# A change to a kernel

A Trainium2 kernel in Tile. Each change is traced through the code before it is run; then its result is given, and at the end why.

## The inputs

From the reference program:

~~~python
D_MODEL = 1024
BATCH = 1
SEQ = 1024
DEPTH = 1
CTX_LEN = 256
GRID_W = 64
D_MIX = D_MODEL
DN_HEAD_DIM = 128
DN_WIDTH = D_MIX // 2
DN_HEADS = DN_WIDTH // DN_HEAD_DIM
DN_CHUNK = 64
RG_WIDTH = D_MIX - DN_WIDTH
RG_BLOCKS = 8
RG_BLOCK_DIM = RG_WIDTH // RG_BLOCKS
RG_C = 8.0
CONV_K = 4
CONV_PAD_L = 2
N_GROUPS = 4
EXPERTS_PER_GROUP = 8
N_EXPERTS = N_GROUPS * EXPERTS_PER_GROUP
TOP_K = 2
D_EXPERT = D_MODEL // 4
DEEP_ALPHA = (2 * DEPTH) ** 0.25
DEEP_BETA = (8 * DEPTH) ** -0.25
LN_EPS = 1e-5
NORM_EPS = 1e-6
SPLITS = (3 * DN_WIDTH, 4 * DN_WIDTH, 4 * DN_WIDTH + 2 * DN_HEADS, 4 * DN_WIDTH + 4 * DN_HEADS,
          4 * DN_WIDTH + 4 * DN_HEADS + RG_WIDTH)
D_IN = 4 * DN_WIDTH + 4 * DN_HEADS + 2 * RG_WIDTH
kernel_name = "hybrid_deltanet_rglru_hmoe_dit"
_first_inputs = setup_inputs
_narrow_inputs = setup_inputs
~~~

The reference program's inputs, by name, type and shape:

~~~text
x: float32 [1, 1024, 1024]
c: float32 [1, 1024]
ctx: float32 [1, 256, 1024]
c_ctx: float32 [1024]
w_ada: float32 [1, 1024, 6144]
b_ada: float32 [1, 6144]
w_in: float32 [1, 1024, 3088]
conv_qkv_w: float32 [1, 4, 1536]
dn_a_log: float32 [1, 2, 4]
dn_dt_bias: float32 [1, 2, 4]
dn_onorm_w: float32 [1, 128]
rg_conv_w: float32 [1, 4, 512]
rg_conv_b: float32 [1, 512]
rg_wa: float32 [1, 2, 8, 64, 64]
rg_ba: float32 [1, 2, 512]
rg_wi: float32 [1, 2, 8, 64, 64]
rg_bi: float32 [1, 2, 512]
rg_lambda: float32 [1, 2, 512]
w_out: float32 [1, 1024, 1024]
ln_g: float32 [1, 2, 1024]
ln_b: float32 [1, 2, 1024]
router_wg: float32 [1, 1024, 4]
router_bg: float32 [1, 4]
router_we: float32 [1, 1024, 32]
router_be: float32 [1, 32]
w_e_gate: float32 [1, 32, 1024, 256]
w_e_up: float32 [1, 32, 1024, 256]
w_e_down: float32 [1, 32, 256, 1024]
~~~

## The kernel

This version passes the check below. Parts that the changes do not touch are left out, as marked.

~~~python
from contextlib import ExitStack
import numpy as np
import concourse.bass as bass
import concourse.tile as tile
from concourse import mybir
from concourse.masks import make_identity
from concourse._compat import with_exitstack
F32 = mybir.dt.float32
F32R = mybir.dt.float32r
I32 = mybir.dt.int32
AF = mybir.ActivationFunctionType
ALU = mybir.AluOpType
AX = mybir.AxisListType
PSUM = bass.MemoryType.PSUM
DRAM = bass.MemoryType.DRAM
P = 128
D = 1024
KT = D // P
NL = 1024
# ... lines 20 to 28 left out
def plan():
    blocks, runs = [], {}
    for b, pieces in enumerate(SHAPE):
# ... lines 32 to 42 left out
    for r in range(32):
        (base, s1), (base2, n2) = (runs[r] + [[runs[r][0][0] + runs[r][0][1], 0]])[:2]
        assert len(runs[r]) <= 2
        ranks.append((base, s1, base2 - s1 - base, s1 + n2))
    several = [b for b, p in enumerate(blocks) if len(p) > 1]
    assert several == list(range(several[0], len(blocks)))
    only = np.full((4, len(several), 128), 8192, dtype=np.float32)
    for j, b in enumerate(several):
        for i, (r, o, n) in enumerate(blocks[b]):
            only[i, j, o:o + n] = 0
    return blocks, ranks, several[0], np.ascontiguousarray(only.transpose(2, 0, 1).reshape(128, -1))
BLOCKS, RANKS, ONE, ONLY = plan()
NBLK = len(BLOCKS)
GROUPS = (0, 2), (2, 4), (6, 2)
PRI = 200
# ... lines 58 to 62 left out
XB, YH = 3, 12
WDVE, RY = (0, 1, 2, 3), 1
SQA, ORP, ZP, YLP = set(range(6, 8)), set(range(0, 8)), set(range(0, 8)), set(range(4, 8))
# ... lines 66 to 72 stand in the diff
         router_wg, router_bg, router_we, router_be, w_up, w_down, ranks, only, out):
    nc = tc.nc
    cst = ctx.enter_context(tc.tile_pool(name="cst", bufs=1))
    cas = ExitStack()
    ca = cas.enter_context(tc.tile_pool(name="ca", bufs=1))
    psx = [None, None, 0, 0]
    def psum_phase(nm, nj):
        if psx[0]:
            psx[0].close()
        psx[0] = ExitStack()
        psx[1] = psx[0].enter_context(tc.tile_pool(name=f"ps{nm}{nj}", bufs=1, space=PSUM, reuse_waits="tile"))
# ... lines 84 to 86 left out
    hp = hps.enter_context(tc.tile_pool(name="hp", bufs=1, side="right"))
    early = ExitStack()
    sb = early.enter_context(tc.tile_pool(name="early", bufs=1))
    def pm():
        return psx[1].tile([P, 512], F32, name="pm", tag="pm", bufs=psx[2])
# ... lines 92 to 94 left out
    def small(shape, name):
        return little[0].tile(shape, F32, name=name, tag=name, bufs=little[1])
    def rsqrt(o, v, n, add=0.0, kind=""):
# ... lines 98 to 112 left out
    half = cst.tile([P, 4], F32, name="half")
    nc.gpsimd.memset(half, -0.5)
    def rsqrt_pool(o, v, mul, add, kind=""):
# ... lines 116 to 122 left out
        nc.gpsimd.tensor_tensor(o, u, half[:, 0:n], op=ALU.pow)
# ... lines 124 to 127 left out
    def paired(t, t0, n):
        if t0 < 1024:
            v = t[:, 0:NL].rearrange("p (a r c) -> p a r c", r=4, c=64)
            return [v[:, :, 0:4:3, :] if t0 == 0 else v[:, ::-1, 2:0:-1, :]]
        v = t[:, NL:NT].rearrange("p (r c) -> p r c", c=64)
        return [v[:, 0:4:3, :], v[:, 2:0:-1, :]]
    ident = cst.tile([P, P], F32, name="ident")
    make_identity(nc, ident)
    sel32 = ca.tile([P, 32], F32, name="sel32")
    nc.vector.tensor_reduce(sel32, ident.rearrange("p (g r) -> p r g", r=32), axis=AX.X, op=ALU.add)
# ... lines 138 to 140 left out
    nc.sync.dma_start(cc[0:8, :], c[0].rearrange("(k p) -> k p", p=P))
    nc.sync.dma_start(cc[8:16, :], c_ctx.rearrange("(k p) -> k p", p=P))
    xt = {}
# ... lines 144 to 149 stand in the diff
    cT = ca.tile([P, KT, 32], F32, name="cT")
    nc.vector.memset(cT, 0.0)
    nc.vector.tensor_copy(cT[:, :, 0:2], p0[:, 0:16].rearrange("p (s k) -> p k s", s=2))
    w_ada_v = w_ada[0].rearrange("(k p) n -> p k n", p=P)
    ada = []
    def ada_rows(n):
        w = sb.tile([P, KT, 512], F32, name="wada", tag="wada", bufs=2)
        ada.append(nc.sync.dma_start(w, w_ada_v[:, :, n * 512:(n + 1) * 512]))
        if n == 0:
            for t in (8, 9):
                xt[t] = sb.tile([P, D], F32, name="xt", tag="xt", bufs=6)
                nc.sync.dma_start(xt[t], ctx_in[0, (t - 8) * P:(t - 7) * P, :])
        pr = pm()
        for k in range(KT):
            g = k % 4
            nc.tensor.matmul(pr[32 * g:32 * g + 32, :], cT[:, k, :], w[:, k, :], start=k < 4, stop=k >= 4)
        r = sb.tile([P, 512], F32, name="rows", tag="rows", bufs=2)
        nc.vector.tensor_copy(r, pr)
# ... lines 168 to 170 left out
    nc.tensor.transpose(p0[:, 16:64], br, ident[0:48, 0:48])
# ... lines 172 to 189 left out
    GT = (256, 512, 512)
    hhi = [hp.tile([P, KT, n], F32R, name=f"hhi{i}") for i, n in enumerate(GT)]
    hlo = [hp.tile([P, KT, n], F32R, name=f"hlo{i}") for i, n in enumerate(GT)]
# ... lines 193 to 197 left out
    for tiles in ((8, 9), (0, 1), (2, 3), (4, 5), (6, 7)):
        mv = sb.tile([P, 2, 2], F32, name="mv", tag="mv", bufs=3)
        for j in range(2):
            st = sb.tile([P, 2, 6], F32, name="st", tag="st", bufs=3)
# ... lines 202 to 218 left out
    for gi, (tiles, t0) in enumerate((((8, 9), 1024), ((0, 1, 2, 3), 0), ((4, 5, 6, 7), 512))):
# ... lines 220 to 223 left out
        for k in range(KT):
            pt = pm()
# ... lines 226 to 315 left out
    early.close()
    wps = ExitStack()
    wp = wps.enter_context(tc.tile_pool(name="wp", bufs=1, side="right"))
    main = ExitStack()
    sb = main.enter_context(tc.tile_pool(name="main", bufs=1))
    def g5(tag, n=NT, bufs=1):
        return sb.tile([P, n], F32, name=tag, tag=tag, bufs=bufs)
    w_in_v = w_in[0].rearrange("(k p) n -> p k n", p=P)
    unit = [0]
    def split_w(src, kk, n):
        raw = wp.tile([P, kk, n], F32, name="wraw", tag="wraw", bufs=PA["WRB"])
        s = nc.sync.dma_start(raw, src)
        if len(ada) < ADAN:
            ada.append(later(s, lastx if RAWX else ada[3]))
        hi = wp.tile([P, kk, n], F32R, name="whi", tag="whi", bufs=2)
        lo = wp.tile([P, kk, n], F32R, name="wlo", tag="wlo", bufs=2)
        i = unit[0]
        unit[0] += 1
        (nc.vector.tensor_copy if i in PA["HIV"] else nc.scalar.copy)(hi, raw)
        (nc.vector if i in PA["LOV"] else nc.gpsimd).tensor_tensor(lo, raw, hi.bitcast(F32), op=ALU.subtract)
        return hi, lo
# ... lines 337 to 349 stand in the diff
        pr = p.rearrange("p (r l) -> p r l", l=L)
        yr = yy.rearrange("p (r l) -> p r l", l=L)
        if bias is None:
            (nc.vector.tensor_scalar_mul if unit[0] in PA["C1V"] else nc.scalar.mul)(yr, pr, w(2))
        else:
            if unit[0] in PA["C1V"]:
                nc.vector.tensor_scalar(yr, pr, w(2), bias, op0=ALU.mult, op1=ALU.add)
            else:
                nc.scalar.activation(yr, pr, AF.Identity, bias=bias, scale=w(2))
        for j in (1, 0, 3):
            s = j - 2
            if s < 0:
                yo, xi = yr[:, :, -s:L], pr[:, :, 0:L + s]
            else:
                yo, xi = yr[:, :, 0:L - s], pr[:, :, s:L]
            nc.vector.scalar_tensor_tensor(yo, xi, w(j), yo, op0=ALU.mult, op1=ALU.add)
    def act_paired(dst, src, t0, n, func):
        d = paired(dst, t0, n)
        if t0 < 1024:
            nc.scalar.activation(d[0], src.rearrange("p (a b c) -> p a b c", b=2, c=64), func)
        else:
            for i in range(2):
                nc.scalar.activation(d[i], src[:, i * P:(i + 1) * P].rearrange("p (b c) -> p b c", c=64), func)
    dsc = ctx.enter_context(tc.tile_pool(name="dsc", bufs=1, space=DRAM))
# ... lines 374 to 395 left out
    done = set()
# ... lines 397 to 404 left out
        while name not in done:
            advance()
    tiles = {}
    def prep_a(h):
        kT = tiles[h, "k"]
        pss = pm()
        sq = g5("t5", bufs=2)
# ... lines 412 to 418 left out
        def tok(src, name):
            dst = g5("t5", bufs=2)
            for m0, m1 in ((0, 4), (4, 8), (8, 10)):
                pt = pm()
# ... lines 423 to 444 left out
        for d in range(2):
# ... lines 446 to 451 left out
            s_ = b if d else inu
# ... lines 453 to 475 left out
        if PA["PSS"]:
            pss = pm()
        sq = g5("t5", bufs=2)
# ... lines 479 to 505 left out
    def prep_b(h, At, bn0, inu):
# ... lines 507 to 542 left out
        ys = []
        for d in range(2):
            py = pm()
# ... lines 546 to 591 left out
    def ada_late():
        for n in range(8):
            pr = pj()
# ... lines 595 to 638 left out
        for gi, src in enumerate((rg_wa, rg_wi)):
# ... lines 640 to 689 left out
    def rg_out(j):
# ... lines 691 to 705 left out
        done.add(f"Y{j}")
        nc.sync.dma_start(yd[:, j, :], y)
    def z_gate(h):
        b_ = PA["ZB"][h]
        need(dict(q="A3", v="A3", a="B2", s="B3")[b_])
        zT = dict(q=lambda: g5("qT", NL), v=lambda: g5("vT")[:, 0:NL], a=lambda: g5("A", bufs=2)[:, 0:NL], s=lambda: g5("s4", NL, 2))[b_]()
# ... lines 712 to 715 left out
    side = ada_late()
    rest_ = [dict(x=rg, z=z_gate, g=rg_out)[c_[0]](int(c_[1])) for c_ in PA["ORD"].split()]
    nu_ = 0
    for w in [head(h) for h in range(4)] + rest_:
        for _ in w:
            nu_ += 1
            for _ in range(PA["ADV2"] if "B2" in done else PA["ADV1"]):
                advance()
            if nu_ > PA["A0"]:
                for _ in range(PA["PER"]):
# ... lines 726 to 731 stand in the diff
    cas.close()
    psx[0].close()
# ... lines 734 to 739 stand in the diff
    wo = ctx.enter_context(tc.tile_pool(name="wo", bufs=1, reuse_waits="tile"))
    fin = ExitStack()
    sb = fin.enter_context(tc.tile_pool(name="fin", bufs=1))
    def iota(name, w, pattern, base, cm, shape=None):
# ... lines 744 to 757 left out
    NONE = float(4 * NL)
    valw = rc.tile([P, 2, 2, 8], F32, name="valw")
    vi = rc.tile([P, 16], I32, name="vi")
    nc.gpsimd.iota(vi, pattern=[[0, 2], [-P, 8]], base=P * 7 - 4 * NL, channel_multiplier=1)
    nc.gpsimd.tensor_copy(valw[:, 0].rearrange("p k s -> p (k s)"), vi)
    rbias = rc.tile([P, 36], F32, name="rbias")
# ... lines 764 to 767 left out
    onl = rc.tile([P, 4, NBLK - ONE], F32, name="onl")
    nc.scalar.dma_start(onl, only.rearrange("p (i b) -> p i b", i=4))
    nc.gpsimd.tensor_scalar(onl, onl, NONE, None, op0=ALU.add)
    p1 = [ps.tile([P, 2, 2, P], F32, name=f"p1_{i}") for i in range(2)]
    p2 = ps.tile([P, 4, P], F32, name="p2")
    p3 = [ps.tile([P, 4, P], F32, name=f"p3_{d}") for d in range(2)]
    more = [ps, 0]
    def pf(use=None):
        if use == 2:
            return more[0].tile([P, 512], F32, name="pu", tag="pu", bufs=1 if more[0] is ps else 2)
        more[1] += 1
        i = more[1] % 2 if use is None else use
        return pfp.tile([P, 512], F32, name="pf", tag=f"pf{i}")
    def fetch(p, context=False):
        slot = 2 - p if context else p % 3
        w = 512 if context else 768
        t = sc.tile([P, 4, w], F32, name=f"st{slot}", tag=f"st{slot}")
        for h in range(4):
            nc.sync.dma_start(t[:, h, :], (spillc if context else spill)[h][:, p, :])
        return t
    def bcast(src, name):
# ... lines 789 to 799 stand in the diff
    def prepare():
        g1 = sb.tile([P, D], F32, name="g1", tag="h2", bufs=B_H2)
        nc.sync.dma_start(g1, md[:, 0:D].to_broadcast([P, D]))
        for i, k in enumerate((4, 5, 6, 7, 0, 1, 2, 3)):
            raw = sb.tile([P, D], F32, name="wor", tag="x1", bufs=XB)
            nc.sync.dma_start(raw, w_out[0, k * P:(k + 1) * P, :])
# ... lines 806 to 813 stand in the diff
        w["r"] = sb.tile([P, KT, 36], F32, name="wr")
        nc.sync.dma_start(w["r"][:, :, 0:4], router_wg[0].rearrange("(k p) g -> p k g", p=P))
        nc.sync.dma_start(w["r"][:, :, 4:36], router_we[0].rearrange("(k p) e -> p k e", p=P))
# ... lines 817 to 822 left out
        shb = sb.tile([P, KT, P], F32, name="shb", tag="hT", bufs=B_HT)
        nc.vector.tensor_copy(shb, mod2[:, 0, :, None].to_broadcast([P, KT, P]))
        yield 2
        pt = pf(2)
        for k in range(KT):
            nc.tensor.matmul(pt[:, 64:100], shb[:, k, :], w["r"][:, k, :], start=k == 0, stop=k == KT - 1)
        nc.vector.tensor_tensor(rbias, rbias, pt[:, 64:100], op=ALU.add)
        nc.vector.tensor_tensor(w["r"], w["r"], mod2[:, 1, :, None].to_broadcast([P, KT, 36]), op=ALU.mult)
    onw = cst.tile([P, 1], F32, name="onw")
# ... lines 832 to 843 stand in the diff
            nc.vector.scalar_tensor_tensor(x1[:, cs], x1[:, cs], a, pw, op0=ALU.mult, op1=ALU.add, **more_)
    def rest():
        for p in range(7, -1, -1):
            ts_ = slice(p * P, (p + 1) * P)
            yr = sb.tile([P, 4, P], F32, name="yr", tag="z", bufs=B_Z)
            nc.sync.dma_start(yr, yd[:, :, ts_])
            x1 = sb.tile([P, D], F32, name="x1", tag="x1", bufs=XB)
            for b in range(2):
                c0 = 64 * (p if (p + b) % 2 == 0 else 15 - p)
                nc.sync.dma_start(x1[64 * b:64 * b + 64, :], x[0, c0:c0 + 64, :])
            yh = sb.tile([P, 4, P], F32R, name="yh", tag="yh", bufs=B_Y)
            yl = sb.tile([P, 4, P], F32R, name="yl", tag="yl", bufs=B_Y)
            nc.scalar.copy(yh, yr)
            nc.gpsimd.tensor_tensor(yl, yr, yh.bitcast(F32), op=ALU.subtract)
            yield 2
            yield from project(yh, yl, 1, x1, ALPHA)
            nc.scalar.dma_start(xd[ts_, :], x1)
            yield RY
    def finish(p):
        ts_ = slice(p * P, (p + 1) * P)
        yh = sb.tile([P, 4, P], F32R, name="yh", tag="yh", bufs=B_Y)
        yl = sb.tile([P, 4, P], F32R, name="yl", tag="yl", bufs=B_Y)
        z = sb.tile([P, 4, P], F32, name="z", tag="z", bufs=B_Z)
        nc.sync.dma_start(z, zd[:, :, ts_])
        x1 = sb.tile([P, D], F32, name="x1", tag="x1", bufs=XB)
        nc.sync.dma_start(x1, xd[ts_, :])
        o = o_[p]
        sq = sb.tile([P, 4, P], F32, name="sq", tag="sq", bufs=B_SQ)
        ms, rq = small([P, 4], "ms"), small([P, 4], "rq")
        if p in SQA:
            for h in range(4):
                nc.scalar.activation(sq[:, h, :], o[:, h, :], AF.Square, accum_out=ms[:, h:h + 1])
        else:
            nc.scalar.activation(sq, o, AF.Square)
            nc.vector.tensor_reduce(ms, sq, axis=AX.X, op=ALU.add)
# ... lines 879 to 881 left out
        pt = pf(1)
        for h in range(4):
            nc.tensor.transpose(pt[:, h * P:(h + 1) * P], o[:, h, :], ident)
        if p in ZP:
            nc.scalar.activation(sq, pt.rearrange("p (h f) -> p h f", f=P), AF.Identity, scale=onw)
            nc.gpsimd.tensor_tensor(z, z, sq, op=ALU.mult)
        else:
            nc.vector.scalar_tensor_tensor(z, pt.rearrange("p (h f) -> p h f", f=P), onw, z, op0=ALU.mult, op1=ALU.mult)
        nc.scalar.copy(yh, z)
        (nc.gpsimd if p in YLP else nc.vector).tensor_tensor(yl, z, yh.bitcast(F32), op=ALU.subtract)
        yield 2
        sums = small([P, 3], "sums")
        yield from project(yh, yl, 0, x1, 1.0, sums)
        h2 = sb.tile([P, D], F32, name="h2", tag="h2", bufs=B_H2)
        nm = small([P, 1], "nmx")
        nc.gpsimd.tensor_scalar(nm, sums[:, 0:1], sums[:, 1:2], -1.0 / D, op0=ALU.add, op1=ALU.mult)
# ... lines 898 to 905 stand in the diff
        rs = stds(x1, nm, h2, ALPHA * ALPHA * LN_EPS, "h")
        nb = small([P, 1], "nb2")
        nc.gpsimd.tensor_tensor(nb, nm, rs, op=ALU.mult)
        nc.scalar.activation(h2, x1, AF.Identity, bias=nb, scale=rs)
        nc.scalar.dma_start(h2d[ts_, :], h2)
        normed.add(p)
        yield YH
        hT = sb.tile([P, KT, P], F32, name="hT", tag="hT", bufs=B_HT)
        for b in range(2):
            pt = pf(2)
            for k in range(4):
                nc.tensor.transpose(pt[:, k * P:(k + 1) * P], h2[:, (4 * b + k) * P:(4 * b + k + 1) * P], ident)
            nc.scalar.copy(hT[:, 4 * b:4 * b + 4, :], pt.rearrange("p (k f) -> p k f", f=P))
            yield 1
        pr = pf(2)
        for k in range(KT):
# ... lines 922 to 928 stand in the diff
        nc.scalar.activation(t, v, AF.Square, bias=nm, accum_out=var)
        rsqrt_pool(rs, var, 1.0 / D, eps, kind)
        return rs
# ... lines 932 to 939 stand in the diff
                    with tc.high_priority(a[2]):
                        a[1] = clock[0] + (next(a[0]) or 1)
                except StopIteration:
                    active.remove(a)
    S = [None] * 4
    st = {}
    for q in ((1, 0), (1, 1), (0, 0), (0, 1), (0, 2)):
        st[q] = fetch(q[1], q[0])
        if q == (1, 1):
            start(prepare())
            tick()
    def scan_step(step):
        first, last = step == 0, step == 19
        lat = step >= 4
        t = step - 4 if lat else step
# ... lines 955 to 957 left out
        s_ = st[not lat, p]
        hf = [slice(64 * ((t + d) % 2), 64 * ((t + d) % 2) + 64) for d in range(2)]
        ab = t % 2
        part = lambda h, name, c0, n=64: s_[:, h, OFF[name] + c0:OFF[name] + c0 + n]
# ... lines 962 to 989 left out
        for i, hh in enumerate(pairs):
# ... lines 991 to 996 left out
            if lat:
                for j, h in enumerate(hh):
                    nc.scalar.mul(vn[:, h, :], p1[i][:, j, 1, :], scol[:, h, 0, ab, m:m + 1])
            yield
        if not last:
            for i, hh in enumerate(pairs):
# ... lines 1003 to 1015 left out
        if lat:
            for i, hh in enumerate(pairs):
                for j, h in enumerate(hh):
                    for d in range(2):
# ... lines 1020 to 1041 stand in the diff
        return rt.tile(shape, dt, name=name, tag=name, bufs=bufs)
    O = T_([P, 2, 8, 4, 8], "O")
    Of = O.rearrange("p k m g e -> p k m (g e)")
    OO = T_([P, 8, 32], "OO")
    pos = T_([P, 8, 32], "pos")
    load = T_([P, 32], "load")
    first, places = [], []
# ... lines 1049 to 1055 stand in the diff
        V.tensor_reduce(mx, v, axis=AX.X, op=ALU.max)
        k = T_([P, nt, n], name + "k")
        V.tensor_tensor(k, v, mx[:, :, None].to_broadcast([P, nt, n]), op=ALU.is_ge)
        V.tensor_tensor(k, k, down8[:, None, 0:n].to_broadcast([P, nt, n]), op=ALU.mult)
        km = T_([P, nt], name + "km")
        V.tensor_reduce(km, k, axis=AX.X, op=ALU.max)
        V.tensor_tensor(k, k, km[:, :, None].to_broadcast([P, nt, n]), op=ALU.is_equal)
        return k, mx
    def choose(s0, n):
        ss = slice(s0, s0 + n)
        G, E4 = lgt[:, 256 + 4 * s0:256 + 4 * (s0 + n)].rearrange("p (m g) -> p m g", g=4), lgt[:, 32 * s0:32 * (s0 + n)].rearrange("p (m e) -> p m e", e=8)
        o1_, m1_ = first_max(E4, 8, 4 * n, "a")
        og, gmx = first_max(G, 4, n, "g")
        yield
        e2 = T_([P, 4 * n, 8], "e2")
        V.scalar_tensor_tensor(e2, o1_, -1e30, E4, op0=ALU.mult, op1=ALU.add)
        o2_, m2_ = first_max(e2, 8, 4 * n, "b")
        yield
        for k, o in enumerate((o1_, o2_)):
            V.tensor_tensor(O[:, k, ss], og[:, :, :, None].to_broadcast([P, n, 4, 8]), o.rearrange("p (m g) e -> p m g e", g=4), op=ALU.mult)
        V.tensor_tensor(OO[:, ss], Of[:, 0, ss], Of[:, 1, ss], op=ALU.add)
        dg = T_([P, n, 4], "dg")
        V.tensor_tensor(dg, G, gmx[:, :, None].to_broadcast([P, n, 4]), op=ALU.subtract)
        nc.scalar.activation(dg, dg, AF.Exp)
        ex = T_([P, n, 4], "ex")
        e1 = T_([P, n], "e1")
        V.tensor_tensor(ex, m2_.rearrange("p (m g) -> p m g", g=4), m1_.rearrange("p (m g) -> p m g", g=4), op=ALU.subtract)
        V.tensor_tensor(ex, ex, og, op=ALU.mult)
        V.tensor_reduce(e1, ex, axis=AX.X, op=ALU.add)
        nc.scalar.activation(e1, e1, AF.Exp)
        yield
        pg = T_([P, n], "pg")
        V.tensor_reduce(pg, dg, axis=AX.X, op=ALU.add)
        V.scalar_tensor_tensor(pg, e1, 1.0, pg, op0=ALU.add, op1=ALU.mult)
# ... lines 1090 to 1095 stand in the diff
        kcol = T_([32, 1], "kcol")
        kd_ = T_([32, 32], "kd_")
# ... lines 1098 to 1114 stand in the diff
    def split(slot, n, name, s0, T_=T_, ge=None):
        ge = T_([P, 2, n, 32], name + "ge") if ge is None else ge
        sk, ski, hii = T_([P, 2, n], name + "sk"), T_([P, 2, n], name + "ski", I32), T_([P, 2, n], name + "hii", I32)
        slo, shi = T_([P, 2, n], name + "slo"), T_([P, 2, n], name + "shi")
        V.tensor_tensor(ge, slot[:, None].to_broadcast([P, 2, n, 32]), Of[:, :, s0:s0 + n], op=ALU.mult)
        V.tensor_reduce(sk, ge, axis=AX.X, op=ALU.add)
        V.tensor_copy(ski, sk)
        V.tensor_scalar(hii, ski, 7, None, op0=ALU.arith_shift_right)
        V.tensor_copy(shi, hii)
        V.tensor_scalar(ski, ski, 127, None, op0=ALU.bitwise_and)
        V.tensor_copy(slo, ski)
        return slo, shi
    def slots(s0, n):
        slot, ge = T_([P, n, 32], "slot"), T_([P, n, 32], "sge")
        p_ = pos[:, s0:s0 + n]
        V.tensor_tensor(ge, p_, bc(kv[:, 1, :], n), op=ALU.is_ge)
        V.tensor_tensor(slot, p_, bc(kv[:, 0, :], n), op=ALU.add)
        V.tensor_tensor(ge, ge, bc(kv[:, 2, :], n), op=ALU.mult)
        V.tensor_tensor(slot, slot, ge, op=ALU.add)
        V.tensor_tensor(ge, p_, bc(kv[:, 3, :], n), op=ALU.is_ge)
# ... lines 1135 to 1141 stand in the diff
        for k in range(2):
            V.tensor_tensor(alo[:, k], io128[:, None, :].to_broadcast([P, n, P]), slo[:, k, :, None].to_broadcast([P, n, P]), op=ALU.is_equal)
        for j in range(2):
            V.tensor_tensor(bv[:, :, :, j, :], bh, valw[:, j, :, s0:s0 + n, None].to_broadcast([P, 2, n, NBLK]), op=ALU.mult)
        return alo, bv
    def table(alo, bv, n, o, start, stop):
        m = 2 * bv.shape[-1]
        for k in range(2):
            for s in range(n):
# ... lines 1151 to 1181 stand in the diff
        pc = before(s0, n)
        yield
# ... lines 1184 to 1216 stand in the diff
    for i, b in enumerate(ORDER):
# ... lines 1218 to 1250 stand in the diff
    for a in xgs:
        nc.gpsimd.memset(a, 0.0)
    route_last()
    ri, wslot = rows_of(ptab, NBLK, "tb")
    rows_to = T_([P, 4, NBLK - ONE], "rows_to", I32)
    V.tensor_tensor(rows_to, ptab[:, None, ONE:NBLK].to_broadcast([P, 4, NBLK - ONE]), onl, op=ALU.add)
    def parts(pieces):
        if len(pieces) == 1:
            return pieces
        k = 64 if all(o % 64 == 0 and n % 64 == 0 for _, o, n in pieces) else 32
        return [(r, i, k) for r, o, n in pieces for i in range(o, o + n, k)]
    class Block:
        def __init__(self, b, pieces, cols, to, weights):
            self.xg, self.pieces, self.cols, self.to, self.weights = xgs[b % 3], pieces, cols, to, weights
            self.used = max(o + n for _, o, n in pieces)
        def gather(self):
            return nc.gpsimd.indirect_dma_start(out=self.xg, out_offset=None, in_=h2d, in_offset=bass.IndirectOffsetOnAxis(ap=self.cols, axis=0),
                                         bounds_check=NL - 1, oob_is_err=False)
        def transpose(self):
            u = self.used
            self.xT = sb.tile([P, KT, P], F32, name="xT", tag="xT", bufs=2)
            for q in range(2):
                pt = pf()
                for k in range(4):
                    nc.tensor.transpose(pt[:, k * P:k * P + u], self.xg[0:u, (4 * q + k) * P:(4 * q + k + 1) * P], ident[0:u, 0:u])
                for k in range(4):
                    i = 4 * q + k
                    if k < 2:
# ... lines 1279 to 1290 stand in the diff
        def turn(self):
            u = self.used
            pt = pf()
            for f in range(2):
                nc.tensor.transpose(pt[:, f * P:f * P + u], self.hid[0:u, f * P:(f + 1) * P], ident[0:u, 0:u])
            self.hT = sb.tile([P, 2, P], F32, name="hT", tag="hT", bufs=2)
# ... lines 1297 to 1316 stand in the diff
            b = ORDER[i]
            to = [rows_to[:, j, b - ONE:b - ONE + 1] for j in range(4)] if b >= ONE else [ri[:, b:b + 1]]
            blocks.append(Block(i, BLOCKS[b], ri[:, b:b + 1], to, wslot[:, b:b + 1]))
            blocks[i].got = blocks[i].gather()
    for i in range(3):
        make(i)
    ahead(-1, -1, after=blocks[2].got)
    blocks[0].transpose()
    for i in range(NBLK + 1):
        if i < NBLK:
            blocks[i].up(W)
            ahead(i, i - 2)
        if i > 0:
            blocks[i - 1].down(Wd)
            ahead(min(i, NBLK - 1), i - 1)
        if i + 1 < NBLK:
            blocks[i + 1].transpose()
            make(i + 3)
        if i < NBLK:
            blocks[i].turn()
    osm = sb.tile([P, D], F32, name="osm", tag="xg1")
    used = [0]
    def O_(shape, name, dt=F32):
# ... lines 1340 to 1347 left out
    V.tensor_scalar(ov, ov, 0.0, 127.0, op0=ALU.max, op1=ALU.add)
    V.tensor_copy(ovi, ov)
    V.tensor_scalar(ovi, ovi, 7, None, op0=ALU.arith_shift_right)
# ... lines 1351 to 1354 left out
    V.tensor_tensor(ov, oin, ov, op=ALU.subtract)
# ... lines 1356 to 1360 left out
    V.tensor_tensor(oslot, pos, bc(ov, 8), op=ALU.add)
    V.scalar_tensor_tensor(oslot, oge, BIG, oslot, op0=ALU.mult, op1=ALU.add)
# ... lines 1363 to 1366 left out
    with tc.For_i(0, nov, 1):
        jn = O_([P, 1], "jn")
        V.tensor_scalar_add(jn, jb, float(NBLK))
        bv = O_([P, 2, 8, 2], "obv")
# ... lines 1371 to 1373 left out
        pt = psm.tile([P, 512], F32, name="ptab", tag="ptab")
        for k in range(2):
            alo = sb.tile([P, 8, P], F32, name="xT", tag="xT", bufs=2)
            V.tensor_tensor(alo, io128[:, None, :].to_broadcast([P, 8, P]), oslo[:, k, :, None].to_broadcast([P, 8, P]), op=ALU.is_equal)
            for s in range(8):
                nc.tensor.matmul(pt[:, 0:2], alo[:, s, :], bv[:, k, s, :], start=k == s == 0, stop=k == 1 and s == 7)
        ori, ow = rows_of(pt, 1, "ob")
# ... lines 1381 to 1383 left out
        V.tensor_reduce(ef, le, axis=AX.X, op=ALU.add)
        ei = O_([1, 1], "ei", I32)
        V.tensor_copy(ei, ef)
        V.tensor_scalar_add(jb, jb, 1.0)
        e = nc.sync.value_load(ei[0:1, 0:1], min_val=0, max_val=31)
# ... lines 1389 to 1409 stand in the diff
        ts, two = (t0, t0 + 1), slice(t0, t0 + 2)
# ... lines 1411 to 1417 stand in the diff
                nc.vector.tensor_scalar_mul(var, var, 1.0 / D)
                nc.vector.tensor_scalar_mul(mean, nm, -1.0)
            else:
# ... lines 1421 to 1424 left out
        for t in ts:
            nc.vector.scalar_tensor_tensor(xs[t], xs[t], mv[:, t, 0:1], lg1, op0=ALU.subtract, op1=ALU.mult)
# ... lines 1427 to 1430 left out
        for t in ts:
            x_ = xs[t]
# ... lines 1433 to 1447 left out
_OUTS = [((1, 1024, 1024), 'float32')]
def kernel(**inputs):
# ... lines 1450 to 1456 left out
    for name, a in {**{n: inputs[n] for n in _INS}, **packed, **_CONSTS}.items():
        a = np.ascontiguousarray(a)
        arrays[f"in_{name}_dram"] = a
        args.append(nc.dram_tensor(f"in_{name}_dram", a.shape, _mybir.dt.from_np(a.dtype), kind="ExternalInput").ap())
    for i, (shape, dtype) in enumerate(_OUTS):
        dt = _mybir.dt.from_np(np.dtype(dtype))
        args.append(nc.dram_tensor(f"out_{i}_dram", shape, dt, kind="ExternalOutput").ap())
# ... lines 1464 to 1466 left out
    got = tuple(r.results[0][f"out_{i}_dram"] for i in range(len(_OUTS)))
    return got[0]
~~~

## The check

Each version is built for the chip and then run in the instruction-level simulator with its race detector on. The run must end, and the outputs must be finite and agree with the reference within bounds. A version can fail by a data race, a semaphore race, a deadlock, NaN or inf, wrong values, a read of memory that it has not written, or a refusal by the build. The simulator fills memory that was never written with NaN and refuses most reads of bytes that still belong to an earlier tile. Tile gives a tile its slot at its first write; tiles of one tag take their slots in the order in which the code first writes them, while other ready work may be reordered; a deadlock over slots is found when the kernel is built.

## Change 1, to the kernel above

~~~diff
--- before.py
+++ after.py
@@ -66,7 +66,7 @@
 YB = 3
 DEPTH = 2
 PA = {'ORD': 'x0 z1 x1 g0 z2 z0 x2 x3 g1 g2 g3 z3', 'ZB': 'qvsa', 'ADV1': 1, 'ADV2': 2, 'PER': 1, 'A0': 0, 'SQB': 1, 'GELU': 0, 'GSTG': 1, 'PM': (4, 4), 'HIV': (3, 8, 10, 14, 17, 20, 23), 'LOV': (2, 4, 21), 'C1V': (0, 1, 3, 4, 5, 14, 15, 19, 23), 'PSS': 0, 'TOK': (('kt', 4), ('v', 4)), 'EMV': 0, 'RGV': 0, 'CVB': 3, 'WRB': 3, 'HO': 'kvq', 'SQP': 0, 'YMA': 0}
-RING = 6, 6
+UNITS = 18
 @with_exitstack
 def hybrid_block(ctx, tc, x, c, ctx_in, c_ctx, w_ada, b_ada, w_in, conv_qkv_w, dn_a_log, dn_dt_bias, dn_onorm_w,
          rg_conv_w, rg_conv_b, rg_wa, rg_ba, rg_wi, rg_bi, rg_lambda, w_out, ln_g, ln_b,
@@ -144,6 +144,9 @@
     def later(s, after):
         tc.add_manual_dep(s.ins, after.ins.name, mybir.DependencyInfo(mybir.DependencyClass.Sync, mybir.DependencyReason.SCHED_ONLY), reason="needed sooner")
         return s
+    def fill(n, after, bank):
+        for _ in range(n):
+            later(nc.tensor.matmul(bank[:, 0:P], ident, ident, start=True, stop=True), after)
     nc.scalar.activation(cc, cc, AF.Silu)
     p0 = pm()
     nc.tensor.transpose(p0[:, 0:16], cc, ident[0:16, 0:16])
@@ -337,13 +340,14 @@
     def mm3(o, lh, ll, rh, rl, start, stop):
         nc.tensor.matmul(o, lh, rh, start=start, stop=False)
         nc.tensor.matmul(o, lh, rl, start=False, stop=False)
-        nc.tensor.matmul(o, ll, rh, start=False, stop=stop)
+        return nc.tensor.matmul(o, ll, rh, start=False, stop=stop)
+    end = []
     def proj_cm(col, ctx_too):
         hi, lo = split_w(w_in_v[:, :, col:col + P], KT, P)
         for gi, t0, n in ((0, 1024, 256), (1, 0, 512), (2, 512, 512))[0 if ctx_too else 1:]:
             p = pj()
             for k in range(KT):
-                mm3(p[:, :n], hi[:, k, :], lo[:, k, :], hhi[gi][:, k, :], hlo[gi][:, k, :], k == 0, k == KT - 1)
+                end[:] = [mm3(p[:, :n], hi[:, k, :], lo[:, k, :], hhi[gi][:, k, :], hlo[gi][:, k, :], k == 0, k == KT - 1)]
             yield p[:, :n], t0, n
     def conv(yy, p, t0, w, bias):
         L = 64 if t0 < 1024 else 256
@@ -726,6 +730,7 @@
                     next(side, None)
     for _ in side:
         pass
+    fill(24, end[0], pm())
     main.close()
     wps.close()
     hps.close()
@@ -734,6 +739,7 @@
     ALPHA = 2.0 ** 0.25
     pfp = ctx.enter_context(tc.tile_pool(name="pf", bufs=1, space=PSUM, reuse_waits="tile"))
     rc = ctx.enter_context(tc.tile_pool(name="rc", bufs=1))
+    rt = ctx.enter_context(tc.tile_pool(name="rt", bufs=1, side="right", reuse_waits="tile"))
     scs, pss = ExitStack(), ExitStack()
     sc = scs.enter_context(tc.tile_pool(name="scan", bufs=1, side="right"))
     ps = pss.enter_context(tc.tile_pool(name="pscan", bufs=1, space=PSUM, reuse_waits="tile"))
@@ -789,11 +795,11 @@
         t = sb.tile([P, D], F32, name=name)
         nc.sync.dma_start(t, src.to_broadcast([P, D]))
         return t
-    whi = [wo.tile([P, KT, 512], F32R, name=f"whi{n}", tag=f"w{2 + n}") for n in range(2)]
-    wlo = [[wo.tile([P, 4, 512], F32R, name=f"wlo{n}{q}", tag=f"d{2 + 2 * n + q}") for q in range(2)] for n in range(2)]
+    whi = [[wo.tile([P, 4, 512], F32R, name=f"whi{n}{q}", tag=f"u{n if q else 10 + n}") for q in range(2)] for n in range(2)]
+    wlo = [[wo.tile([P, 4, 512], F32R, name=f"wlo{n}{q}", tag=f"u{2 + n if q else 12 + n}") for q in range(2)] for n in range(2)]
     lgt = rc.tile([P, 288], F32, name="lgt")
     h2d = dsc.tile([NL, D], F32, name="h2d", tag="h2d")
-    acc = [dsc.tile([NL, 512], F32, name=f"acc{q}", tag=f"acc{q}") for q in range(2)]
+    acc = dsc.tile([NL, D], F32, name="acc", tag="acc")
     xd = dsc.tile([NL, D], F32, name="xd", tag="xd")
     mod2 = rc.tile([P, 2, KT], F32, name="mod2")
     w = {}
@@ -806,8 +812,8 @@
             (nc.vector if i in WDVE else nc.gpsimd).tensor_tensor(raw, raw, g1, op=ALU.mult)
             for n in range(2):
                 cs = slice(n * 512, (n + 1) * 512)
-                nc.scalar.copy(whi[n][:, k, :], raw[:, cs])
-                nc.gpsimd.tensor_tensor(wlo[n][k // 4][:, k % 4, :], raw[:, cs], whi[n][:, k, :].bitcast(F32), op=ALU.subtract)
+                nc.scalar.copy(whi[n][k // 4][:, k % 4, :], raw[:, cs])
+                nc.gpsimd.tensor_tensor(wlo[n][k // 4][:, k % 4, :], raw[:, cs], whi[n][k // 4][:, k % 4, :].bitcast(F32), op=ALU.subtract)
             if i == 3:
                 start(rest())
             yield 3 if i < 4 else 8
@@ -832,12 +838,13 @@
     nc.sync.dma_start(onw, dn_onorm_w[0].rearrange("(p o) -> p o", o=1))
     o_ = {}
     normed, through = set(), set()
+    seen = []
     def project(yh, yl, half, x1, a, sums=None):
         for n in range(2):
             cs = slice(n * 512, (n + 1) * 512)
             pw = pf(n if half else 0)
             for k in range(4):
-                mm3(pw, yh[:, k, :], yl[:, k, :], whi[n][:, 4 * half + k, :], wlo[n][half][:, k, :], k == 0, k == 3)
+                end[:] = [mm3(pw, yh[:, k, :], yl[:, k, :], whi[n][half][:, k, :], wlo[n][half][:, k, :], k == 0, k == 3)]
                 if k % 2:
                     yield 1
             more_ = dict(accum_out=sums[:, n:n + 1]) if sums is not None else {}
@@ -898,8 +905,7 @@
         rs = stds(x1, nm, h2, LN_EPS, "x")
         nc.vector.scalar_tensor_tensor(x1, x1, nm, w["lg"], op0=ALU.add, op1=ALU.mult)
         nc.vector.scalar_tensor_tensor(x1, x1, rs, w["lb"], op0=ALU.mult, op1=ALU.add, accum_out=sums[:, 2:3])
-        for q in range(2):
-            nc.scalar.dma_start(acc[q][ts_, :], x1[:, q * 512:(q + 1) * 512])
+        nc.scalar.dma_start(acc[ts_, :], x1)
         yield 2
         nm = small([P, 1], "nmh")
         nc.gpsimd.tensor_scalar(nm, sums[:, 2:3], -1.0 / D, None, op0=ALU.mult)
@@ -922,7 +928,7 @@
             nc.tensor.matmul(pr[:, 0:36], hT[:, k, :], w["r"][:, k, :], start=k == 0, stop=k == KT - 1)
         s_ = 7 - p
         nc.vector.tensor_tensor(lgt[:, 32 * s_:32 * s_ + 32], pr[:, 4:36], rbias[:, 4:36], op=ALU.add)
-        nc.vector.tensor_tensor(lgt[:, 256 + 4 * s_:260 + 4 * s_], pr[:, 0:4], rbias[:, 0:4], op=ALU.add)
+        seen[:] = [nc.vector.tensor_tensor(lgt[:, 256 + 4 * s_:260 + 4 * s_], pr[:, 0:4], rbias[:, 0:4], op=ALU.add)]
         through.add(p)
     def stds(v, nm, t, eps, kind):
         var, rs = small([P, 1], "var" + kind), small([P, 1], "rs2" + kind)
@@ -932,8 +938,13 @@
     active, clock = [], [0]
     def start(g, before=0):
         active.append([g, clock[0], before])
+    routes = []
     def tick():
         clock[0] += 1
+        for r in list(routes):
+            if r[0] in through and (r[1] is ps or more[0] is not ps):
+                routes.remove(r)
+                start(r[2]())
         for a in list(active):
             if a[1] <= clock[0]:
                 try:
@@ -1020,22 +1031,6 @@
                         nc.tensor.matmul(p2[hf[d], h, :], part(h, "p", 64 * d)[hf[d]], vn[hf[d], h, :], start=True, stop=True)
                 nc.vector.tensor_tensor(o_[p][:, 2 * i:2 * i + 2, :], p2[:, 2 * i:2 * i + 2, :], o_[p][:, 2 * i:2 * i + 2, :], op=ALU.add)
                 yield
-    for step in range(20):
-        t = step - 4
-        for _ in scan_step(step):
-            tick()
-        if 1 <= t <= 5:
-            st[0, t + 2] = fetch(t + 2)
-        elif 8 <= t <= 12:
-            st[0, 12 - t] = fetch(12 - t)
-        if t >= 8:
-            start(finish(15 - t), PRI if t >= 14 else 0)
-    scs.close()
-    pss.close()
-    psm = ctx.enter_context(tc.tile_pool(name="psm", bufs=1, space=PSUM, reuse_waits="tile"))
-    rt = ctx.enter_context(tc.tile_pool(name="rt", bufs=1, side="right", reuse_waits="tile"))
-    me = ctx.enter_context(tc.tile_pool(name="me", bufs=1, side="right", reuse_waits="tile"))
-    more[0] = psm
     V = nc.vector
     BIG = float(1 << 20)
     def T_(shape, name, dt=F32, bufs=1):
@@ -1049,7 +1044,6 @@
     nE = T_([P, 32], "nE")
     kv = T_([P, 4, 32], "kv")
     permi = T_([1, 32], "permi", I32)
-    ptab = psm.tile([P, 512], F32, name="ptab", tag="ptab")
     bc = lambda a, n: a[:, None, :].to_broadcast([P, n, 32])
     def first_max(v, n, nt, name):
         mx = T_([P, nt], name + "mx")
@@ -1090,6 +1084,8 @@
         V.reciprocal(pg, pg)
         V.tensor_copy(valw[:, 1, 0, ss], pg)
         V.tensor_tensor(valw[:, 1, 1, ss], pg, e1, op=ALU.mult)
+    def bank():
+        return pf(2) if more[0] is ps else psm.tile([P, 512], F32, name="py", tag="py", bufs=3)
     def rank(load):
         key = T_([P, 32], "key")
         V.scalar_tensor_tensor(key, load, 32.0, iodn, op0=ALU.mult, op1=ALU.add)
@@ -1098,17 +1094,15 @@
         V.tensor_tensor(kd_, key[0:32, :], ident[0:32, 0:32], op=ALU.mult)
         V.tensor_reduce(kcol, kd_, axis=AX.X, op=ALU.add)
         V.tensor_scalar(kd_, key[0:32, :], kcol, None, op0=ALU.is_lt)
-        pk = psm.tile([P, 512], F32, name="py", tag="py", bufs=3)
+        pk = bank()
         nc.tensor.matmul(pk[:, 0:32], on128[0:32, :], kd_, start=True, stop=True)
-        yield
         rt_ = T_([32, 32], "rt_")
         V.tensor_scalar(rt_, pk[0:32, 0:32], iocol[0:32, :], None, op0=ALU.is_equal)
         re = T_([32, 32], "re")
         V.transpose(re, rt_)
         nc.tensor.matmul(pk[0:1, 256:288], iocol[0:32, :], re, start=True, stop=True)
         V.tensor_copy(permi, pk[0:1, 256:288])
-        yield
-        krt = T_([32, 4, 32], "krt")
+        krt = T_([P, 4, 32], "bk")[0:32]
         V.tensor_tensor(krt, rt_[:, None, :].to_broadcast([32, 4, 32]), kr[:, :, None].to_broadcast([32, 4, 32]), op=ALU.mult)
         nc.tensor.matmul(pk[:, 64:192], on128[0:32, :], krt, start=True, stop=True)
         V.tensor_copy(kv, pk[:, 64:192].rearrange("p (i e) -> p i e", e=32))
@@ -1135,7 +1129,7 @@
         V.scalar_tensor_tensor(slot, ge, BIG, slot, op0=ALU.mult, op1=ALU.add)
         slo, shi = split(slot, n, "m", s0)
         if not places:
-            places.append(wo.tile([P, 2, 8, P], F32, name="places", tag="d5"))
+            places.append(wo.tile([P, 2, 8, P], F32, name="places", tag="u13"))
         alo = places[0][:, :, s0:s0 + n, :]
         bh, bv = T_([P, 2, n, NBLK], "bh"), T_([P, 2, n, 2, NBLK], "bv")
         V.tensor_tensor(bh, io128[:, None, None, 0:NBLK].to_broadcast([P, 2, n, NBLK]), shi[:, :, :, None].to_broadcast([P, 2, n, NBLK]), op=ALU.is_equal)
@@ -1151,31 +1145,34 @@
                 nc.tensor.matmul(o[:, 0:m], alo[:, k, s, :], bv[:, k, s], start=start and k == s == 0, stop=stop and k == 1 and s == n - 1)
     def rows_of(pt, n, name):
         ri, w = T_([P, n], name + "ri", I32), T_([P, n], name + "w")
-        V.tensor_scalar(ri, pt[:, 0:n], NONE, None, op0=ALU.add)
+        got = V.tensor_scalar(ri, pt[:, 0:n], NONE, None, op0=ALU.add)
         V.tensor_copy(w, pt[:, n:2 * n])
+        if n == NBLK:
+            fill(26, got, psm.tile([P, 512], F32, name="py", tag="py", bufs=3))
         return ri, w
     def before(s0, n):
         Z = T_([P, n + 1, 32], "Z")
         V.memset(Z[:, 0, :], 0.0)
         for m in range(n):
             V.tensor_tensor(Z[:, m + 1, :], Z[:, m, :], OO[:, s0 + m], op=ALU.add)
-        pc = psm.tile([P, 512], F32, name="py", tag="py", bufs=3)
+        pc = bank()
         nc.tensor.matmul(pc[:, 0:32 * n + 32], on128, Z, start=True, stop=False)
         nc.tensor.matmul(pc[:, 0:32 * n], lts, OO[:, s0:s0 + n], start=False, stop=True)
         return pc
     def counted(s0, n, pc):
         V.tensor_tensor(pos[:, s0:s0 + n, :], pc[:, 0:32 * n].rearrange("p (m e) -> p m e", e=32), bc(load, n), op=ALU.add)
-        V.tensor_tensor(nE if s0 + n == 8 else load, pc[:, 32 * n:32 * n + 32], load, op=ALU.add)
+        return V.tensor_tensor(nE if s0 + n == 8 else load, pc[:, 32 * n:32 * n + 32], load, op=ALU.add)
     def route_first():
         s0, n = GROUPS[0]
-        yield from choose(s0, n)
-        pc = before(s0, n)
-        yield
+        for _ in choose(s0, n):
+            yield
         with tc.high_priority(300):
+            pc = before(s0, n)
             V.tensor_copy(load, pc[:, 32 * n:32 * n + 32])
-            yield from rank(load)
-        V.tensor_copy(pos[:, 0:n, :], pc[:, 0:32 * n].rearrange("p (m e) -> p m e", e=32))
-        ahead(-1, -1, 2)
+            V.tensor_copy(pos[:, 0:n, :], pc[:, 0:32 * n].rearrange("p (m e) -> p m e", e=32))
+            rank(load)
+        known.append(True)
+        ahead(-1, -1)
     def route_mid():
         s0, n = GROUPS[1]
         yield from choose(s0, n)
@@ -1184,33 +1181,39 @@
         counted(s0, n, pc)
         while 0 not in normed:
             yield
+        fill(10, end[0], psm.tile([P, 512], F32, name="py", tag="py", bufs=3))
         for s0, n in GROUPS[0:2]:
             table(*slots(s0, n), n, ptab, s0 == 0, False)
             yield
     def route_last():
         s0, n = GROUPS[2]
+        fill(18, seen[0], psm.tile([P, 512], F32, name="py", tag="py", bufs=3))
         for _ in choose(s0, n):
             pass
-        counted(s0, n, before(s0, n))
+        got = counted(s0, n, before(s0, n))
+        fill(14, got, psm.tile([P, 512], F32, name="py", tag="py", bufs=3))
         table(*slots(s0, n), n, ptab, False, True)
-    sb_moe = []
-    def place(tag, shape, i, last):
-        pool = me if i < 2 else wo if i <= last else sb_moe[0]
-        return pool.tile(shape, F32, name=f"{tag}{i}", tag=f"{tag}{i}")
+    sb_moe = {}
+    known = []
+    def pool_of(i):
+        return wo if i < 4 or 10 <= i < 14 and "me" in sb_moe else sb_moe.get("me") if i < 10 else sb_moe.get("moe") if i >= 14 else None
+    def place(i, shape):
+        return pool_of(i).tile(shape, F32, name=f"u{i}", tag=f"u{i}")
     loads = []
     def behind(s, after):
         for o in ([after] if after is not None else []) + loads[-DEPTH:][:1] * (len(loads) >= DEPTH):
             tc.add_manual_dep(s.ins, o.ins.name, mybir.DependencyInfo(mybir.DependencyClass.Sync, mybir.DependencyReason.SCHED_ONLY), reason="needed sooner")
         loads.append(s)
-    def load_w(e, i, after=None):
-        w = place("w", [P, KT, 512], i, 3)
-        sl = bass.ds(e, 1)
-        src = w_up[sl].rearrange("o p (k f) -> p (o k) f", k=KT)
-        for q in range(2):
-            behind(nc.sync.dma_start(w[:, 4 * q:4 * q + 4, :], src[:, 4 * q:4 * q + 4, :]), None if q else after)
-        return w
-    def load_d(e, i, after=None):
-        w = place("d", [P, 2, D], i, 5)
+    def load_w(e, places, after=None):
+        ws = []
+        src = w_up[bass.ds(e, 1)].rearrange("o p (k f) -> p (o k) f", k=KT)
+        for q, i in enumerate(places):
+            w = place(i, [P, 4, 512])
+            behind(nc.sync.dma_start(w, src[:, 4 * q:4 * q + 4, :]), None if q else after)
+            ws.append(w)
+        return ws
+    def load_d(e, places, after=None):
+        w = place(places[0], [P, 2, D])
         behind(nc.sync.dma_start(w, w_down[bass.ds(e, 1)].rearrange("o p (k f) -> p (o k) f", k=2)), after)
         return w
     uses = {}
@@ -1218,33 +1221,52 @@
         for r, _, _ in BLOCKS[b]:
             uses.setdefault(r, []).append(i)
     regs, W, Wd = {}, {}, {}
-    free = [list(range(n)) for n in RING]
+    free = list(range(UNITS))
     held = [{}, {}]
-    def ahead(done, done_d, most=32, after=None):
-        for h, f, k in zip(held, free, (done, done_d)):
+    def ahead(done, done_d, after=None):
+        for h, k in zip(held, (done, done_d)):
             for r in sorted(h, key=lambda r: uses[r][-1]):
                 if uses[r][-1] <= k:
-                    f.append(h.pop(r))
-        for r in list(uses)[:most]:
-            for ws, h, f, load, last in ((W, held[0], free[0], load_w, 3), (Wd, held[1], free[1], load_d, 5)):
-                if r not in ws and f and (sb_moe or f[0] <= last):
+                    free.extend(h.pop(r))
+        if not known:
+            return
+        for r in uses:
+            for ws, h, load, n in ((W, held[0], load_w, 2), (Wd, held[1], load_d, 1)):
+                if r not in ws:
+                    if len(free) < n or any(pool_of(i) is None for i in free[:n]):
+                        return
                     if r not in regs:
                         regs[r] = nc.sync.value_load(permi[0:1, r:r + 1], min_val=0, max_val=31)
-                    h[r] = f.pop(0)
+                    h[r] = free[:n]
+                    del free[:n]
                     ws[r] = load(regs[r], h[r], after)
-    parts_ = [route_first, route_mid]
-    while active:
-        for (s0, n), go in zip(GROUPS, list(parts_)):
-            if go and 8 - s0 - n in through:
-                parts_[GROUPS.index((s0, n))] = None
-                start(go())
+    routes[:] = [(8 - sum(GROUPS[0]), ps, route_first), (8 - sum(GROUPS[1]), None, route_mid)]
+    for step in range(20):
+        t = step - 4
+        for _ in scan_step(step):
+            tick()
+        if 1 <= t <= 5:
+            st[0, t + 2] = fetch(t + 2)
+        elif 8 <= t <= 12:
+            st[0, 12 - t] = fetch(12 - t)
+        if t >= 8:
+            start(finish(15 - t), PRI if t >= 14 else 0)
+    scs.close()
+    pss.close()
+    psm = ctx.enter_context(tc.tile_pool(name="psm", bufs=1, space=PSUM, reuse_waits="tile"))
+    me = ctx.enter_context(tc.tile_pool(name="me", bufs=1, side="right", reuse_waits="tile"))
+    more[0] = psm
+    ptab = psm.tile([P, 512], F32, name="ptab", tag="ptab")
+    sb_moe["me"] = me
+    ahead(-1, -1)
+    while active or routes:
         tick()
     fin.close()
     more[0] = None
     little[:] = cst, 2
     sb = ctx.enter_context(tc.tile_pool(name="moe", bufs=1, reuse_waits="tile"))
-    sb_moe.append(sb)
-    ahead(-1, -1, 4)
+    sb_moe["moe"] = sb
+    ahead(-1, -1)
     gt2 = sb.tile([P, D], F32, name="gt2", tag="gt2")
     nc.scalar.dma_start(gt2, md[:, 3072:4096].to_broadcast([P, D]))
     xgs = [sb.tile([P, D], F32, name=f"xg{i}", tag=f"xg{i}") for i in range(3)]
@@ -1279,12 +1301,20 @@
                         nc.scalar.activation(self.xT[:, i, 0:u], pt[:, k * P:k * P + u], AF.Identity, bias=mod2[:, 0, i:i + 1], scale=mod2[:, 1, i:i + 1])
                     else:
                         nc.vector.tensor_scalar(self.xT[:, i, 0:u], pt[:, k * P:k * P + u], mod2[:, 1, i:i + 1], mod2[:, 0, i:i + 1], op0=ALU.mult, op1=ALU.add)
+        def in_turn(self):
+            last = []
+            def turn(m):
+                if last and len(self.pieces) > 1:
+                    later(m, last[0])
+                last[:] = [m]
+            return turn
         def up(self, ws):
             u = self.used
             pu = psm.tile([P, 512], F32, name="pu", tag="pu", bufs=2)
+            turn = self.in_turn()
             for k in range(KT):
                 for r, o, n in parts(self.pieces):
-                    nc.tensor.matmul(pu[o:o + n, :], self.xT[:, k, o:o + n], ws[r][:, k, :], start=k == 0, stop=k == KT - 1)
+                    turn(nc.tensor.matmul(pu[o:o + n, :], self.xT[:, k, o:o + n], ws[r][k // 4][:, k % 4, :], start=k == 0, stop=k == KT - 1))
             self.hid = sb.tile([P, 256], F32, name="hid", tag="hid", bufs=2)
             nc.scalar.activation(self.hid[0:u], pu[0:u, 0:256], AF.Silu)
             nc.vector.tensor_tensor(self.hid[0:u], self.hid[0:u], pu[0:u, 256:512], op=ALU.mult)
@@ -1297,20 +1327,18 @@
             nc.scalar.copy(self.hT[:, :, 0:u], pt[:, 0:256].rearrange("p (f t) -> p f t", t=P)[:, :, 0:u])
         def down(self, ws):
             u = self.used
-            ys = []
+            turn = self.in_turn()
+            y = sb.tile([P, D], F32, name="y", tag="y", bufs=YB)
             for q in range(2):
-                y = sb.tile([P, 512], F32, name="y", tag="y", bufs=2 * YB)
-                ys.append(y)
                 qs = slice(q * 512, (q + 1) * 512)
                 py = psm.tile([P, 512], F32, name="py", tag="py", bufs=3)
                 for f in range(2):
                     for r, o, n in parts(self.pieces):
-                        nc.tensor.matmul(py[o:o + n, :], self.hT[:, f, o:o + n], ws[r][:, f, qs], start=f == 0, stop=f == 1)
-                nc.vector.scalar_tensor_tensor(y[0:u], py[0:u, :], self.weights[0:u], gt2[0:u, qs], op0=ALU.mult, op1=ALU.mult)
+                        turn(nc.tensor.matmul(py[o:o + n, :], self.hT[:, f, o:o + n], ws[r][:, f, qs], start=f == 0, stop=f == 1))
+                nc.vector.scalar_tensor_tensor(y[0:u, qs], py[0:u, :], self.weights[0:u], gt2[0:u, qs], op0=ALU.mult, op1=ALU.mult)
             for (r, o, n), to in zip(self.pieces, self.to):
-                for q, y in enumerate(ys):
-                    nc.gpsimd.indirect_dma_start(out=acc[q], out_offset=bass.IndirectOffsetOnAxis(ap=to[0:o + n], axis=0), in_=y[0:o + n], in_offset=None,
-                                                 bounds_check=NL - 1, oob_is_err=False, compute_op=ALU.add)
+                nc.gpsimd.indirect_dma_start(out=acc, out_offset=bass.IndirectOffsetOnAxis(ap=to[0:o + n], axis=0), in_=y[0:o + n], in_offset=None,
+                                             bounds_check=NL - 1, oob_is_err=False, compute_op=ALU.add)
     blocks = []
     def make(i):
         if i < NBLK:
@@ -1389,21 +1417,20 @@
         one = Block(0, [(0, 0, P)], ori, [ori], ow)
         one.gather()
         one.transpose()
-        one.up([load_w(e, 0)])
+        one.up([load_w(e, (0, 1))])
         one.turn()
-        one.down([load_d(e, 0)])
-    gb = place("w", [P, 2, D], 2, 3)
+        one.down([load_d(e, (2,))])
+    gb = place(3, [P, 2, D])
     lg1, lb1 = gb[:, 0, :], gb[:, 1, :]
     nc.sync.dma_start(lg1, ln_g[0, 1:2, :].to_broadcast([P, D]))
     nc.sync.dma_start(lb1, ln_b[0, 1:2, :].to_broadcast([P, D]))
     xs = []
     for i in range(4):
-        x2 = place("d", [P, 2, D], 1 + i, 5)
+        x2 = place(4 + i, [P, 2, D])
         for q in range(2):
             t = 2 * i + q
             xs.append(x2[:, q, :])
-            for h in range(2):
-                nc.sync.dma_start(xs[t][:, h * 512:(h + 1) * 512], acc[h][t * P:(t + 1) * P, :])
+            nc.sync.dma_start(xs[t], acc[t * P:(t + 1) * P, :])
     mv = cst.tile([P, 8, 2], F32, name="mv3")
     rs = cst.tile([P, 8], F32, name="rs3")
     for t0 in range(0, 8, 2):
@@ -1411,7 +1438,7 @@
         for t in ts:
             x_, mean, var = xs[t], mv[:, t, 0:1], mv[:, t, 1:2]
             if t in (3, 5, 6, 7):
-                sq = sb.tile([P, D], F32, name="sq2", tag="xT", bufs=2)
+                sq = sb.tile([P, D], F32, name="sq2", tag="y", bufs=YB)
                 nm = small([P, 1], "nm3")
                 nc.scalar.activation(sq, x_, AF.Identity, scale=-1.0 / D, accum_out=nm)
                 nc.scalar.activation(sq, x_, AF.Square, bias=nm, accum_out=var)
~~~

### Trace

1. Hunks in order.
 - `RING` becomes `UNITS = 18`.
 - `fill` adds dummy fp32 matmuls into a bank, each with a manual dependence.
 - `mm3` returns its last matmul, and `end` holds it. `fill(24, end[0], pm())` comes before `main.close()`.
 - Pool `rt` opens before `scan`.
 - `whi`/`wlo` become eight 8 KiB tiles on tags u0–u3 and u10–u13. `acc` becomes one [NL, D] tensor.
 - `prepare`, `project` and the `acc` store in `finish` follow. `seen` and `routes` are new, and `tick` starts routes.
 - The scan loop moves below the routing definitions. `bank()` picks `pu` or `py`.
 - `rank` loses its yields, and `krt` takes tag `bk`. `places` moves from d5 to u13.
 - `rows_of`, `route_mid` and `route_last` get fills.
 - `pool_of`, `place`, `load_w`, `load_d` and `ahead` use one list of units.
 - `up`/`down` get ordered matmuls and a full-width `y`. The tail loads change units, and `sq2` takes tag `y`.

2. `fill`: the operands are `ident` (fp32, SBUF, 128x128) and the output is `bank[:, 0:P]` in PSUM with start and stop set. This is legal for the tensor engine. The dependence points from an earlier instruction to the new matmul. `end[0]` before `main.close()` was set by `proj_cm`; in `route_mid` it was set by `project`. `seen[0]` is set once any `finish` ends. Every name has a value before its first use.

3. `rank(load)` is now a plain call. Would it return an unrun generator? Both `yield` lines are removed, and no printed line of `rank` yields, so it executes. Two banks on tag `pu` with `bufs=1`: `pc` is read by the copies to `load` and `pos`, both before `rank` asks for `pk`. `pc` is therefore free when `pk` is first written. The copy of `pos` was moved above `rank`, and it needs only `pc`. No cycle arises there.

4. `krt = T_([P, 4, 32], "bk")[0:32]`: `first_max(e2, 8, 4 * n, "b")` makes its `k` under the name `bk`, shape [P, 4n, 8]. That is 64 elements for n=2 and 128 for n=4, so `krt` with 128 fits. `o2_` is last read when `O[:, 1]` is written, before `rank`. The next `bk` tile comes in `route_mid`, after `krt`'s matmul in code. This use is sound.

5. Space: `wo` had two 16 KiB and four 8 KiB tiles, 64 KiB in all; now it has u0–u3 and u10–u13, again 64 KiB. `me` was 2x16 + 2x8 = 48 KiB and is now u4–u9, 48 KiB. `moe` had w4 and w5, 32 KiB, and now has u14–u17, 32 KiB. `rt` now stands beside `scan` (three 12 KiB `st` tiles and tiles on omitted lines). That total cannot be formed, and the sizes of `fin` are left out.

6. Early loads at the end of `route_first`, during the scan: `known` is set and `free` = 0..17. The first expert takes W on [0, 1] and Wd on [2]. The second wants W on [3, 4], `pool_of(4)` is `sb_moe.get("me")`, which is None, and `ahead` returns. u0–u2 hold the half-1 tiles `whi01`, `whi11` and `wlo01`, which `rest` reads. `rest` takes 2 + 4 + 1 = 7 ticks a row, 56 in all, starting near tick 10. The first `finish` starts only after step 12, and `route_first` needs `6 in through`, well after that. `rest` appears to have ended by then, though the yields on omitted lines blur the count.

7. After the scan: `more[0] = psm`, `sb_moe["me"] = me`, then `ahead(-1, -1)`. Which units does it reach? `pool_of` gives `wo if i < 4 or 10 <= i < 14 and "me" in sb_moe`, so 10–13 open at the same moment as 4–9. By hand, with `free` = 3..17:
 - Second expert: W [3, 4], Wd [5].
 - Third expert: W [6, 7], Wd [8].
 - Fourth expert: W [9, 10], Wd [11].
 - Fifth expert: W [12, 13].
 - The fifth's Wd wants 14, `pool_of(14)` is None, and it returns.
 So u13 gets a weight tile, first written by the DMA in `load_w`.

8. Who else uses u13? There are two. `wlo[1][0]` (tag `12 + n`, n=1) is read by `finish`, and `places` is made in `slots` as `wo.tile([P, 2, 8, P], ..., tag="u13")`. `slots` runs first from `route_mid`, which is started only when `more[0] is not ps` and which also waits for `0 in normed`. If `known` is already true, the code order of first writes on u13 is `wlo10`, W of the fifth expert, `places`.

9. Could `known` be late enough to reverse that order? `finish(6)` starts after step 13 and reaches `through` in about 2+4+2+12+1+1 = 22 ticks plus omitted ones; `choose` adds three. `finish(0)` starts after step 19 and needs about 8 more ticks, plus omitted ones, to reach `normed`. Six scan steps, each with several yields, lie between. `known` therefore comes before `0 in normed`. If `route_first` ended only after the scan, its own `ahead(-1, -1)` would open the same units, still before `slots`.

10. Now the waits. The pool gives tag u13 one slot. `places`' first write, the `is_equal` into `alo`, needs the fifth expert's second W tile to be released. That release needs all its readers: `ws[r][k // 4]` in `up`. `up` reads `xT`, which comes from `self.xg`, filled by `gather` with `ri`. `ri` comes from `rows_of(ptab, ...)`, and `ptab` is written by `table(*slots(...))`, which reads `places`. The chain closes on itself. Priority cannot break it, since tiles of one tag are first written in code order. The old code avoided it: `ahead(-1, -1, 2)` and then `ahead(-1, -1, 4)` reached only d0–d3 before `route_last`, and `places` was on d5.

11. u10, u11 and u12 are less serious. Their loads wait for `whi00`, `whi10` and `wlo00`, last read in `finish(0)`, and those matmuls do not need the new weights. That alone gives a delay, not a cycle.

12. Remaining places. `acc` of width D matches `y` [P, D] and the plain row scatter; successive accumulates are tracked on one tensor. `y` with `bufs=YB` is written in both halves before the scatter. `sq2` on tag `y` has the same shape. In the overflow loop `load_w(e, (0, 1))`, `load_d(e, (2,))` and `place(3, ...)` are all in `wo`; `place(4 + i, ...)` for i=0..3 is in `me`. `in_turn` only adds forward order between matmuls.

13. Weighing: the cycle over u13 follows from printed lines on every schedule and is met at build time. The unformed space sum for `rt` beside `scan` is only possible. The forecast is a slot deadlock found when the kernel is built.

Verdict before the run: it deadlocks (chance of passing: 4 in 100).

### Result

The version deadlocked.

~~~text
DeadlockException: Deadlock detected!
Tile mslo_7676 (needed by I-7684, InstTensorCopy from kernel.py::1119) is waiting for a slot of tag 'mslo' (without tag= or offset=, a tile's tag is its name) of pool 'rt' (bufs=1); all of that tag's slots are held by mslo_7643.
Tile bv_7686 (needed by I-7690, InstTensorTensor from kernel.py::1139) is waiting for a slot of tag 'bv' (without tag= or offset=, a tile's tag is its name) of pool 'rt' (bufs=1); all of that tag's slots are held by bv_7654.
Tile places_7652 (needed by I-7656, InstTensorTensor from kernel.py::1137) is waiting for a slot of tag 'u13' of pool 'wo' (bufs=1); all of that tag's slots are held by u13_7405.
Tile osm_9801 (needed by I-9837, InstMemset from kernel.py::1394) is waiting for a slot of tag 'xg1' of pool 'moe' (bufs=1); all of that tag's slots are held by xg1_7772.
Tile osp_9812 (needed by I-9813, InstTensorTensor from kernel.py::1388) is waiting for a slot of tag 'xg2' of pool 'moe' (bufs=1); all of that tag's slots are held by xg2_7773.
Tile mski_7874 (needed by I-7880, InstTensorCopy from kernel.py::1115) is waiting for a slot of tag 'mski' (without tag= or offset=, a tile's tag is its name) of pool 'rt' (bufs=1); all of that tag's slots are held by mski_7674.
Tile u0_8002 (needed by I-8003, InstDMACopy from kernel.py::1212) is waiting for a slot of tag 'u0' (without tag= or offset=, a tile's tag is its name) of pool 'wo' (bufs=1); all of that tag's slots are held by u0_6801.
If the tiles on a line above must be live at the same time, raise bufs= for their tag or give some of them another tag.
  line 1491, in kernel: with _tile.TileContext(nc, schedule_with_timeline_sim=True) as tc:
~~~

## Trying a fix

Step 10 found this cycle. In the message, `places_7652` waits for tag `u13` of pool `wo`, held by `u13_7405`, the fifth expert's weight tile. A repair must keep unit 13 from `ahead` until `route_last` has used `places`; gating `pool_of` does so without another buffer.

~~~diff
--- before.py
+++ after.py
@@ -1194,8 +1194,9 @@
         fill(14, got, psm.tile([P, 512], F32, name="py", tag="py", bufs=3))
         table(*slots(s0, n), n, ptab, False, True)
+        sb_moe["routed"] = wo
     sb_moe = {}
     known = []
     def pool_of(i):
-        return wo if i < 4 or 10 <= i < 14 and "me" in sb_moe else sb_moe.get("me") if i < 10 else sb_moe.get("moe") if i >= 14 else None
+        return wo if i < 4 or 10 <= i < 13 and "me" in sb_moe else sb_moe.get("me") if i < 10 else sb_moe.get("moe") if i >= 14 else sb_moe.get("routed") if i == 13 else None
     def place(i, shape):
         return pool_of(i).tile(shape, F32, name=f"u{i}", tag=f"u{i}")
~~~

Before routing ends, `ahead` stops at W [12, 13] with four experts loaded. The call after `make` then opens unit 13 and reaches all 18 units, six experts. First writes on `u13` become `wlo10`, `places`, weights, so no weight load stands before `places`. Space totals and later unit order stay the same. The remaining risk is a second fault that the deadlock hid, in the early loads or the reordered matmuls. Chance of passing: 77 in 100.

The patched version passed the check.

The run confirms that the gate in `pool_of` removes the build deadlock; the patched version was not run on a chip. The patch cures the fault and gives up prefetching the fifth and sixth experts before routing ends.

"A repair must keep unit 13 from `ahead`" is too strong: `places` could take a tag of its own, if 8 KiB more could be found for it. "The call after `make` then opens unit 13" is loose: the flag set in `route_last` opens it, and that call is the first to take it.

## Why change 1 failed

With one slot to a tag and first writes in code order, a tile must not come after a holder whose readers depend on it. The rule comes from the check's description and the message.

Before the change `places` sat on `d5`, while `ahead(-1, -1, 2)` and `ahead(-1, -1, 4)` loaded at most `d0` to `d3` before `route_last()`.

On a chip. The build stops while the instructions are being ordered, so no program exists and nothing reaches a chip.

The trace in hindsight. The forecast was right, and by the real cause. Step 10 decided it, on step 7's allocation and step 9's order; these three hold.

Recounted and confirmed: `rest` takes 7 ticks a row, 56 in all; `finish` takes 22 printed ticks to `through`; `wo` is 64 KiB before and after; `krt` holds 128 elements in tag `bk`.

Steps 6 and 9 rested partly on ticks in left-out lines, though step 9 also covered the late case. Step 5 left open the space of `rt` beside `scan`. The patched version keeps that layout and passed, so this doubt is settled. It also keeps the lines that steps 3, 4, 11 and 12 judged harmless, and the check found no fault in them. Step 12 reads as if `place(3, ...)` stood in the overflow loop. It stands after the loop, and its pool is `wo` as stated.

To carry over. When tiles loaded ahead and another buffer share a one-slot tag, run the allocator by hand up to the first write of that buffer. Check that no tile takes the tag before the buffer if its readers need what is computed from the buffer.
